# A change to a kernel

A Trainium2 kernel in Tile for eight cores. Each change is traced through the code before it is run; then its result is given, and at the end why.

## The inputs

From the reference program:

~~~python
D_MODEL = 2048
BATCH = 1
SEQ = 256
DEPTH = 1
CHUNK = 64
Q_BLOCK = 128
FOX_HEADS = 8
FOX_HEAD_DIM = 128
FOX_WIDTH = FOX_HEADS * FOX_HEAD_DIM
HG_HEADS = 8
HG_KEY_DIM = 128
HG_VAL_DIM = 128
HG_KW = HG_HEADS * HG_KEY_DIM
HG_VW = HG_HEADS * HG_VAL_DIM
PEER_HEADS = 8
PEER_NKEYS = 128
PEER_EXPERTS = PEER_NKEYS * PEER_NKEYS
PEER_DKEY = 256
PEER_HALF = PEER_DKEY // 2
PEER_TOPK = 16
PEER_TOK_BLOCK = 128
EPS = 1e-6
SPLIT_SIZES = (FOX_WIDTH, FOX_WIDTH, FOX_WIDTH, FOX_HEADS,
               HG_KW, HG_KW, HG_VW, HG_VW,
               D_MODEL, D_MODEL)
N_IN = sum(SPLIT_SIZES)
kernel_name = "fox_hgrn2_peer_gated_hybrid"
_drawn_inputs = setup_float32
def setup_float32(seed: int = 0) -> dict:
    key = jax.random.key(0)
    ks = jax.random.split(key, 16)
    f32 = jnp.float32
    nrm = lambda k, shape, s: (jax.random.normal(k, shape, f32) * s)
    return {
        "x": nrm(ks[0], (BATCH, SEQ, D_MODEL), 1.0),
        "norm1_g": 1.0 + nrm(ks[1], (DEPTH, D_MODEL), 0.02),
        "w_in": nrm(ks[2], (DEPTH, D_MODEL, N_IN), D_MODEL ** -0.5),
        "fox_f_bias": 2.0 + nrm(ks[3], (DEPTH, FOX_HEADS), 0.1),
        "hg_lb_logits": nrm(ks[4], (DEPTH + 1, HG_KW), 0.1),
        "hg_norm_g": 1.0 + nrm(ks[5], (DEPTH, HG_VW), 0.02),
        "w_a_up": nrm(ks[6], (DEPTH, FOX_WIDTH, D_MODEL), FOX_WIDTH ** -0.5),
        "w_b_up": nrm(ks[7], (DEPTH, HG_VW, D_MODEL), HG_VW ** -0.5),
        "w_o": nrm(ks[8], (DEPTH, D_MODEL, D_MODEL), D_MODEL ** -0.5),
        "norm2_g": 1.0 + nrm(ks[9], (DEPTH, D_MODEL), 0.02),
        "peer_wq": nrm(ks[10], (DEPTH, D_MODEL, PEER_HEADS * PEER_DKEY), D_MODEL ** -0.5),
        "peer_keys": nrm(ks[11], (DEPTH, PEER_HEADS, 2, PEER_NKEYS, PEER_HALF), PEER_HALF ** -0.5),
        "peer_u": nrm(ks[12], (DEPTH, PEER_EXPERTS, D_MODEL), D_MODEL ** -0.5),
        "peer_v": nrm(ks[13], (DEPTH, PEER_EXPERTS, D_MODEL), (PEER_HEADS * PEER_TOPK) ** -0.5),
        "norm_f_g": 1.0 + nrm(ks[14], (D_MODEL,), 0.02),
    }
def setup_float32(seed=0):
    import zlib
    import numpy as np
    out = dict(_drawn_inputs(seed))
    spreads = {}
    factors = {'norm1_g': 4.518,
     'fox_f_bias': 3.882,
     'hg_lb_logits': 8.0,
     'hg_norm_g': 21.357,
     'norm2_g': 64.0,
     'norm_f_g': 7.763}
    for name, (base, spread) in spreads.items():
        noise = np.random.default_rng([zlib.crc32(name.encode()), seed]).standard_normal(out[name].shape)
        drawn = base * np.exp(spread * noise) if base else spread * noise
        out[name] = __import__('jax').numpy.asarray(drawn.astype(out[name].dtype))
    for name, factor in factors.items():
        out[name] = (out[name] * factor).astype(out[name].dtype)
    return out
def setup_inputs():
    return {k: jnp.asarray(v).astype(jnp.bfloat16) for k, v in setup_float32(0).items()}
~~~

## The kernel

This version passes the check below. Parts that the changes do not touch are left out, as marked.

~~~python
from contextlib import ExitStack
import numpy as np
import ml_dtypes
import concourse.bass as bass
import concourse.tile as tile
from concourse import mybir
BF = mybir.dt.bfloat16
F32 = mybir.dt.float32
U8 = mybir.dt.uint8
U32 = mybir.dt.uint32
ALU = mybir.AluOpType
AF = mybir.ActivationFunctionType
AX = mybir.AxisListType
RG = [list(range(8))]
EPS = 1e-6
NEG = -1.0e30
S4, S8 = 24, 7
ALL = ("core_a", "core_b", "hbm")
def input_shard_spec():
    return {
        "hg_lb_logits": (None, ALL),
        "hg_norm_g": (None, ALL),
# ... lines 23 to 32 left out
def _tables():
    idx = np.arange(128)
    ident = np.eye(128)
    sel = np.zeros((128, 64))
    sel[idx, idx % 16] = 1
    sel[idx, 32 + 16 + idx % 16] = 1
    cm = np.where(idx[None] <= idx[:, None], 0.0, NEG)
    tri = (idx[:, None] <= idx[None]).astype(np.float32)
    cb = np.concatenate([ident, np.tile(idx[None], (128, 1)), cm, tri, sel], axis=1).astype(ml_dtypes.bfloat16)
# ... lines 42 to 49 left out
def kernel(tc, ins, outs):
    E = mybir.EngineType
    with tc.manual_schedule(engines={E.PE, E.Activation, E.DVE, E.SP, E.Pool}):
        _body(tc, ins, outs)
def _body(tc, ins, outs):
# ... lines 55 to 58 left out
    V, S, G, T = nc.vector, nc.scalar, nc.gpsimd, nc.tensor
    class Exchange:
        def __init__(self, dests):
            self.cm = tc.collective(replica_groups=RG, shared_outs=[d for d in dests], sems=len(dests))
            self.cc = self.cm.__enter__()
            self.n = 0
        def send(self, o, i, kind, pat, sizes=None):
            sem = self.cc.sems[self.n]
            self.n += 1
            inc = self.cc.remote_dma_broadcast_einops(o, i, remote_sem=sem, sizes=sizes, **{kind: pat})
            return sem, inc, o
        def wait(self, h):
            self.cc.wait_inc(h[0], h[1], acquire=[h[2]])
        def close(self):
            self.cm.__exit__(None, None, None)
    with ExitStack() as top:
        const = top.enter_context(tc.sbuf_pool(name="const", bufs=1))
        psum = top.enter_context(tc.psum_pool(name="psum", bufs=1))
        long = top.enter_context(tc.sbuf_pool(name="long", bufs=1))
        big = top.enter_context(tc.sbuf_pool(name="big", bufs=1))
        nbig = [0]
        def slot(shape, dt=BF, tag="s4", bufs=S4):
            nbig[0] += 1
            return big.tile(shape, dt, name=f"{tag}_{nbig[0]}", tag=tag, bufs=bufs)
        def s8(shape, dt=BF):
            return slot(shape, dt, "s8", S8)
        nps = [0]
        def ps(shape, dt=F32, tag="ps", bufs=6):
            nps[0] += 1
            return psum.tile(shape, dt, name=f"ps{nps[0]}", tag=tag, bufs=bufs)
        epa = ExitStack()
        pa = epa.enter_context(tc.sbuf_pool(name="pa", bufs=1, side="right"))
        cb = const.tile([128, 576], BF, name="cb")
        cu = pa.tile([128, 5, 128], U8, name="cu")
        ident, iota, cmask = (cb[:, i * 128 : i * 128 + 128] for i in range(3))
        sel = [cb[:, 512:544], cb[:, 544:576]]
        loads = []
        def ld(out, in_, win=0, after=None):
            h = nc.sync.dma_start(out=out, in_=in_)
            for name in ([loads[-win]] if win else []) + ([after.ins.name] if after is not None else []):
                tc.add_manual_dep(
                    h.ins, name,
                    mybir.DependencyInfo(mybir.DependencyClass.Sync, mybir.DependencyReason.DATA),
                    reason="bounds the loads in flight",
                )
            loads.append(h.ins.name)
# ... lines 105 to 108 left out
        g1n = pa.tile([16, 128], BF, name="g1n")
        S.dma_start(out=g1n[:], in_=ins["norm1_g"][0].rearrange("(k p) -> k p", p=128))
        ld(xn[:, 1, :], x0[128:256, :])
        lbl = pa.tile([128, 2], BF, name="lbl")
        S.dma_start(out=lbl[:], in_=ins["hg_lb_logits"][:, :].rearrange("l k -> k l"))
        fb = pa.tile([128, 1], BF, name="fb")
        S.dma_start(out=fb[:], in_=ins["fox_f_bias"][:, :].to_broadcast([128, 1]))
        pid = nc.sync.partition_id()
        w0 = ins["w_in"][0].rearrange("(k p) n -> p k n", p=128)
        W = {}
        def wload(name, off, stride, n, win=0):
            t = slot([128, 16, n]) if n == 128 else s8([128, 16, n])
            for h in range(1 if n < 256 else 2):
                ks = slice(0, 16) if n < 256 else slice(h * 8, h * 8 + 8)
                ld(t[:, ks, :], w0[:, ks, bass.ds(pid * stride + off, n)], win=win)
            W[name] = t
# ... lines 125 to 127 left out
        wfv = pa.tile([128, 16, 129], BF, name="w_fv")
# ... lines 129 to 134 left out
        gbc = pa.tile([128, 128], BF, name="gbc")
# ... lines 136 to 141 left out
        ld(wb[:], ins["w_b_up"][0].rearrange("(k p) n -> p k n", p=128), win=2)
        u0 = ins["peer_u"][0]
        v0 = ins["peer_v"][0]
        UN = {}
        PT = (1,)
        def uload(i, after=None):
            UN[i] = slot([128, 2048])
            u = u0[i * 128 : i * 128 + 128, :]
            if i not in PT:
                uv = u.rearrange("(m j) (a f) -> a j m f", m=4, a=4)
                for a in range(4):
                    ld(
                        UN[i][a * 32 : a * 32 + 32, :].rearrange("p (m f) -> p m f", m=4), uv[a],
                        win=0 if after is not None else 8, after=after if a == 0 else None,
                    )
            else:
                ld(UN[i][:], u, win=5 if i == 1 else 2, after=after)
        UT = {}
        def uhalf(i, g, act):
            if g == 0:
                UT[i] = slot([128, 16, 128])
            tp = ps([128, 8, 128], BF, tag="tr", bufs=2)
            un = UN[i][:].rearrange("p (q k) -> p k q", k=16)
            for k in range(8):
                T.transpose(tp[:, k, :], un[:, g * 8 + k], ident)
            if act:
                S.copy(UT[i][:, g * 8 : g * 8 + 8, :], tp[:])
            else:
                V.tensor_copy(UT[i][:, g * 8 : g * 8 + 8, :], tp[:])
        def ublocks(i):
            UT[i] = slot([128, 8, 128, 2])
            V.transpose(
                UT[i][:].rearrange("p k j s -> p (k j s)").bitcast(U32).rearrange("p (k m j) -> p m k j", k=8, m=4),
                UN[i][:].bitcast(U32).rearrange("p (m q k) -> p m k q", m=4, k=8),
            )
        def ut(i, k):
            return UT[i][:, k, :] if i in PT else UT[i][:, k // 2, :, k % 2]
        xo = long.tile([128, 2, 256], BF, name="xo")
        g2 = long.tile([128, 2], BF, name="g2")
        kn = long.tile([128, 2, 128], BF, name="kn")
        oaA = slot([128, 8, 256])
        obA = slot([128, 8, 256])
        mgA = [slot([128, 8, 256]) for _ in range(2)]
        hiA = [slot([128, 8, 256]) for _ in range(2)]
        ssA = long.tile([8, 256], F32, name="ssA")
        x1A = long.tile([128, 8, 64], BF, name="x1A")
        X1 = Exchange([oaA[:], obA[:], mgA[0][:], mgA[1][:], hiA[0][:], hiA[1][:], ssA[:], x1A[:]])
        neghalf = const.tile([128, 2], F32, name="neghalf")
        G.memset(neghalf[:], -0.5)
        onesf = const.tile([128, 128], F32, name="onesf")
        G.memset(onesf[:], 1.0)
        ones = const.tile([128, 1], BF, name="ones")
        G.memset(ones[:], 1.0)
        one_t = pa.tile([128, 256], F32, name="one_t")
        G.memset(one_t[:], 1.0)
        AT = pa.tile([128, 3, 128], BF, name="AT")
        G.memset(AT[:], 0.0)
        identf = const.tile([128, 128], F32, name="identf")
        G.tensor_copy(identf[:], ident)
        trif = pa.tile([128, 128], F32, name="trif")
        G.tensor_copy(trif[:], cb[:, 384:512])
        ident2 = const.tile([128, 128], BF, name="ident2")
        iota8 = const.tile([128, 128, 8], BF, name="iota8")
        S.preload_act_table_set("sigmoid_and_others")
        junk = slot([128, 2048])
        ss1 = pa.tile([128, 2], F32, name="ss1")
        for tt in range(2):
            S.activation(junk[:], xn[:, tt, :], AF.Square, accum_out=ss1[:, tt : tt + 1])
        g1p = ps([128, 16], BF)
        g1T = pa.tile([128, 16], F32, name="g1T")
        hT = s8([128, 16, 256])
        ms1 = pa.tile([128, 2], F32, name="ms1")
        rstd = pa.tile([128, 2], F32, name="rstd")
        for tt in range(2):
# ... lines 216 to 232 left out
        lbd = pa.tile([128, 1], F32, name="lbd")
        V.tensor_tensor(lbd[:], lbl[:, 0:1], lbl[:, 1:2], ALU.subtract)
        lb = pa.tile([128, 1], F32, name="lb")
        S.activation(lb[:], lbd[:], AF.Sigmoid)
        oml = pa.tile([128, 1], F32, name="oml")
        V.tensor_scalar(oml[:], lb[:], -1.0, 1.0, ALU.mult, ALU.add)
        noml = pa.tile([128, 1], F32, name="noml")
        V.tensor_scalar(noml[:], lb[:], 1.0, None, ALU.subtract)
        fbf = pa.tile([128, 1], F32, name="fbf")
        V.tensor_copy(fbf[:], fb[:])
        def z_cols(w, c0=0):
            p = ps([128, 256])
            for k in range(16):
                T.matmul(p[:], lhsT=w[:, k, c0 : c0 + 128], rhs=hT[:, k, :], start=k == 0, stop=k == 15)
            return p
        def z_rows(w, n):
            p = ps([128, 2, n])
            for tt in range(2):
                for k in range(16):
                    T.matmul(
                        p[:, tt, :], lhsT=hT[:, k, tt * 128 : tt * 128 + 128], rhs=w[:, k, :n],
                        start=k == 0, stop=k == 15,
                    )
            return p
        phf = ps([128, 256])
        rstdh = pa.tile([128, 2], F32, name="rstdh")
        dg = pa.tile([128, 2, 128], F32, name="dg")
# ... lines 260 to 268 left out
        rbc = pa.tile([128, 256], F32, name="rbc")
        V.tensor_copy(rbc[:], rbp[:])
        zhf = pa.tile([128, 256], F32, name="zhf")
        V.tensor_tensor(zhf[:], phf[:], rbc[:], ALU.mult)
        sgf = pa.tile([128, 256], F32, name="sgf")
# ... lines 274 to 276 left out
        fg = pa.tile([128, 256], F32, name="fg")
        V.tensor_scalar(fg[:], sgf[:], oml[:], lb[:], ALU.mult, ALU.add)
        kin = pa.tile([128, 256], F32, name="kin")
        V.tensor_scalar(kin[:], sgf[:], noml[:], oml[:], ALU.mult, ALU.add)
        p = z_cols(W["hq"])
        zhq = pa.tile([128, 256], F32, name="zhq")
        V.tensor_tensor(zhq[:], p[:], rbc[:], ALU.mult)
        sgq = pa.tile([128, 256], F32, name="sgq")
        S.activation(sgq[:], zhq[:], AF.Sigmoid)
        S.preload_act_table_set("natural_log_exp_and_others")
        logf = pa.tile([128, 256], F32, name="logf")
        S.activation(logf[:], fg[:], AF.Ln)
        b = pa.tile([128, 256], F32, name="b")
        V.tensor_tensor_scan(b[:], one_t[:], logf[:], 0.0, ALU.mult, ALU.add)
        th = {}
        def gate_z(nme, ct):
            if nme not in th:
                th[nme] = (
                    slot([128, 2, 256], F32, "s2", 4),
                    slot([128, 2, 256], F32, "s2", 4),
                )
            p = z_cols(W[nme], ct * 128)
            V.tensor_tensor(th[nme][0][:, ct, :], p[:], rbc[:], ALU.mult)
        def gate_t(nme, ct):
            z, t = th[nme]
            S.activation(t[:, ct, :], z[:, ct, :], AF.Tanh, scale=0.5)
# ... lines 303 to 305 left out
        zf = pa.tile([128, 2], F32, name="zf")
        V.tensor_tensor(zf[:], pfv[:, :, 128], rstd[:], ALU.mult)
        V.tensor_scalar(zf[:], zf[:], fbf[:], None, ALU.add)
        az = pa.tile([128, 2], F32, name="az")
# ... lines 310 to 312 left out
        zneg = pa.tile([128, 2], F32, name="zneg")
        V.tensor_scalar(zneg[:], zf[:], -1.0, 0.0, ALU.mult, ALU.max)
        qin = pa.tile([128, 256], F32, name="qin")
        G.tensor_tensor(qin[:], zhq[:], sgq[:], ALU.mult)
        G.tensor_copy(iota8[:], iota.unsqueeze(2).to_broadcast([128, 128, 8]))
        fv = pa.tile([128, 2, 128], BF, name="fv")
        for tt in range(2):
            S.activation(fv[:, tt, :], pfv[:, tt, 0:128], AF.Copy, scale=rstd[:, tt : tt + 1])
        nlf = pa.tile([128, 2], F32, name="nlf")
        nlb = pa.tile([128, 2, 128], F32, name="nlb")
        LV = (128, 64, 32, 16, 8)
        DE = s8([128, 7, 256], F32)
        EE = s8([128, 7, 256], F32)
        XX = slot([128, 7, 256])
        def blk(ap, h):
            return ap.rearrange("p (n s h) -> p n s h", s=2, h=h)
# ... lines 329 to 350 left out
        qT = pa.tile([128, 256], BF, name="qT")
# ... lines 352 to 359 left out
        kT = pa.tile([128, 256], BF, name="kT")
        V.scalar_tensor_tensor(kT[:], p[:], 128.0**-0.5, rbc[:], ALU.mult, ALU.mult)
        SP = ps([128, 384])
# ... lines 363 to 384 left out
        for tt in (1, 0):
            n = 128 * (tt + 1)
            nm = pa.tile([128, 1], F32, name=f"nm{tt}")
            V.tensor_reduce(nm[:], spv[tt], axis=AX.X, op=ALU.max, negate=True)
            pes[tt] = pa.tile([128, 256], F32, name=f"pe{tt}")
            lss[tt] = pa.tile([128, 1], F32, name=f"ls{tt}")
            S.activation(pes[tt][:, :n], spv[tt], AF.Exp, bias=nm[:], accum_out=lss[tt][:])
        def score(m):
            V.copy_predicated(AT[:, 0:2, :], cu[:, m, :].unsqueeze(1).to_broadcast([128, 2, 128]), pl0[:, 0:2, :] if m == 4 else pls[m // 2][:, m % 2])
        score(0)
        score(1)
        for tt in (1, 0):
            n = 128 * (tt + 1)
            rl = pa.tile([128, 1], F32, name=f"rl{tt}")
            V.reciprocal(rl[:], lss[tt][:])
            nms[tt] = pa.tile([128, 256], BF, name=f"pn{tt}")
# ... lines 401 to 403 left out
        pT = pa.tile([128, 3, 128], BF, name="pT")
        ptp = ps([128, 3, 128], BF, tag="tr", bufs=2)
        for tt in (1, 0):
            for kt in range(tt + 1):
                T.transpose(ptp[:, tt + kt, :], nms[tt][:, kt * 128 : kt * 128 + 128], ident)
        V.tensor_copy(pT[:], ptp[:])
        score(4)
        V.tensor_copy(AT[:, 2, :], pl0[:, 2, :])
        hv = pa.tile([128, 2, 128], BF, name="hv")
        for tt in range(2):
            V.tensor_scalar(hv[:, tt, :], phi[:, tt, :], rstd[:, tt : tt + 1], None, ALU.mult)
        def z_hg(tt):
            p = ps([128, 128])
            for k in range(16):
                T.matmul(
                    p[:], lhsT=hT[:, k, tt * 128 : tt * 128 + 128], rhs=W["hg"][:, k, :],
                    start=k == 0, stop=k == 15,
                )
            return p
# ... lines 423 to 427 left out
        oa = pa.tile([128, 256], BF, name="oa")
# ... lines 429 to 431 left out
        thg = pa.tile([128, 2, 128], F32, name="thg")
        zg = pa.tile([128, 2, 128], F32, name="zg")
        gs = pa.tile([128, 2, 128], F32, name="gs")
        for tt in range(2):
# ... lines 436 to 441 left out
        sso = pa.tile([128, 2], F32, name="sso")
        for tt in range(2):
            S.activation(junk[:, :128], po[:, tt, :], AF.Square, accum_out=sso[:, tt : tt + 1])
        V.tensor_scalar(sso[:], sso[:], 1.0 / 128, EPS, ALU.mult, ALU.add)
        ro = pa.tile([128, 2], F32, name="ro")
        G.tensor_tensor(ro[:], sso[:], neghalf[:], ALU.pow)
        ob = pa.tile([128, 2, 128], BF, name="ob")
        obp = ps([128, 256], BF, tag="tr", bufs=2)
        for tt in range(2):
            V.scalar_tensor_tensor(gs[:, tt, :], thg[:, tt, :], 1.0, zg[:, tt, :], ALU.add, ALU.mult)
            V.scalar_tensor_tensor(ob[:, tt, :], po[:, tt, :], ro[:, tt : tt + 1], gs[:, tt, :], ALU.mult, ALU.mult)
        gate_t("ga", 0)
# ... lines 454 to 456 left out
        for tt in range(2):
            T.transpose(obp[:, tt * 128 : tt * 128 + 128], ob[:, tt, :], ident)
        obT = pa.tile([128, 256], BF, name="obT")
# ... lines 460 to 469 left out
        gate_t("gb", 1)
        X1.wait(h_oa)
        X1.wait(h_ob)
        def up(w, oA, ct):
            p = ps([128, 256])
            for r in range(8):
                T.matmul(
                    p[:], lhsT=w[:, r, ct * 128 : ct * 128 + 128], rhs=oA[:, r, :],
                    start=r == 0, stop=r == 7,
                )
            return p
        h_mg, m1 = [], []
        for ct in range(2):
            m1.append(pa.tile([128, 256], F32, name=f"m1{ct}"))
            p = up(wa, oaA, ct)
            V.scalar_tensor_tensor(m1[ct][:], th["ga"][1][:, ct, :], 1.0, p[:], ALU.add, ALU.mult)
        for ct in range(2):
            m2 = pa.tile([128, 256], F32, name=f"m2{ct}")
            p = up(wb, obA, ct)
            V.scalar_tensor_tensor(m2[:], th["gb"][1][:, ct, :], 1.0, p[:], ALU.add, ALU.mult)
            mg = pa.tile([128, 256], BF, name=f"mg{ct}")
# ... lines 491 to 496 left out
        for h in h_mg:
            X1.wait(h)
        g2h = long.tile([128, 2], F32, name="g2h")
        V.tensor_scalar(g2h[:], g2[:], 0.5, None, ALU.mult)
        wq = s8([128, 16, 256])
        wqv = ins["peer_wq"][0].rearrange("(p k) n -> p k n", k=16)
        for h in range(2):
            ld(wq[h * 64 : h * 64 + 64], wqv[h * 64 : h * 64 + 64], after=mg_done if h == 0 else None)
        pb = top.enter_context(tc.sbuf_pool(name="pb", bufs=1, side="right", reuse_waits="tile"))
        x1s = pb.tile([128, 8, 64], BF, name="x1s")
        sq = pb.tile([128, 2, 256], BF, name="sq")
        px, h_hi = [ps([128, 256]) for _ in range(2)], []
        def residual(dt):
            for tt in range(2):
                T.matmul(
                    px[dt][:, tt * 128 : tt * 128 + 128], lhsT=xo[:, tt, dt:256:2], rhs=ident2[:],
                    start=False, stop=False,
                )
        def wo_part(dt, ct):
            for r in range(8):
                T.matmul(
                    px[dt][:], lhsT=wo[:, ct * 8 + r, dt:256:2], rhs=mgA[ct][:, r, :],
                    start=ct == 0 and r == 0, stop=ct == 1 and r == 7,
                )
        def x1_out(dt):
            hi = pb.tile([128, 256], BF, name=f"hi{dt}")
            hi_done = V.tensor_scalar(hi[:], px[dt][:], g2h[:, dt : dt + 1], None, ALU.mult)
            S.activation(sq[:, dt, :], px[dt][:], AF.Square, scale=0.5)
            h_hi.append(X1.send(hiA[dt][:], hi[:], "repeat", "R (i k) f -> S (R i) k f", {"k": 8}))
            V.tensor_scalar(
                x1s[:].rearrange("p s (d t r) -> p d t s r", d=2, t=2)[:, dt],
                px[dt][:].rearrange("p (t s r) -> p t s r", t=2, s=8),
                0.5, None, ALU.mult,
            )
            return hi_done
# ... lines 532 to 544 left out
        ssr = pb.tile([1, 256], F32, name="ssr")
# ... lines 546 to 548 left out
        for h in (*h_hi, h_ss, h_x1):
            X1.wait(h)
        X1.close()
        kTk = long.tile([128, 2, 128], BF, name="kTk")
# ... lines 553 to 556 left out
        qh = pb.tile([128, 2, 256], BF, name="qh")
        ql = pb.tile([128, 2, 256], BF, name="ql")
# ... lines 559 to 573 left out
        gf = pb.tile([32, 2048], BF, name="gf")
        ld(gf[:], ins["norm_f_g"][None, :].to_broadcast([32, 2048]))
        Vt = {}
        def vload(i, h):
            if h == 0:
                Vt[i] = slot([128, 2048])
            c = slice(h * 1024, h * 1024 + 1024)
            ld(Vt[i][:, c], v0[i * 128 : i * 128 + 128, c], win=3)
        for i in range(3):
            vload(i, 0)
        rt = pb.tile([128, 96], BF, name="rt")
        GR = s8([128, 2, 8, 256])
        Gr = [GR[:, t] for t in range(2)]
        FO = s8([128, 2, 2048])
        rcv = [pb.tile([128, 2, 512], BF, name=f"rcv{dc}") for dc in range(3)]
        rl0 = pb.tile([128, 512], BF, name="rl0")
        rl1 = [pb.tile([128, 256], BF, name=f"rl1{h}") for h in range(2)]
        rfA = pb.tile([128, 2, 1], F32, name="rfA")
        X2 = Exchange(
            [rt[:], Gr[0], Gr[1]]
            + [rcv[dc][:].rearrange("p a b -> p (a b)") for dc in range(3)]
            + [rl0[:], rl1[0][:], rl1[1][:]]
            + [FO[:, :, c : c + 256] for c in range(0, 2048, 256)]
            + [rfA[:]]
        )
        r2tp = ps([128, 2])
        for tt in range(2):
            T.matmul(r2tp[:, tt : tt + 1], lhsT=ssA[:, tt * 128 : tt * 128 + 128], rhs=onesf[:8, 0:1], start=True, stop=True)
        r2t = pb.tile([128, 2], F32, name="r2t")
# ... lines 603 to 605 left out
        for tt in range(2):
# ... lines 607 to 612 left out
        d2 = pb.tile([128, 2, 128], F32, name="d2")
        for tt in range(2):
            G.tensor_scalar(d2[:, tt, :], identf[:], r2t[:, tt : tt + 1], None, ALU.mult)
        r2b = pb.tile([128, 256], F32, name="r2b")
        rsrc = pb.tile([16, 8, 96], BF, name="rsrc")
        R = [dict() for _ in range(2)]
        def rt_tile(name, shape, dt=F32):
            for tt in range(2):
                R[tt][name] = pb.tile(shape, dt, name=f"{name}{tt}")
        rt_tile("sc", [128, 2, 128])
        rt_tile("mx", [128, 2, 16])
        rt_tile("mi", [128, 2, 16], U32)
        rt_tile("s2", [128, 2, 128])
        rt_tile("mif", [128, 2, 16], BF)
        rt_tile("cand", [128, 16, 16])
        rt_tile("bv", [128, 16])
        rt_tile("pos", [128, 16], U32)
        rt_tile("cd2", [128, 256])
        rt_tile("ab", [128, 2, 16], U32)
        rt_tile("abf", [128, 2, 16], BF)
        rt_tile("nm", [128, 1])
        rt_tile("ge", [128, 16])
# ... lines 635 to 638 left out
        def route():
# ... lines 640 to 674 left out
            def places(c, e):
                for tt in range(2):
                    e.tensor_tensor(
                        R[tt][f"oh{c}"][:],
                        iota[:, :16].unsqueeze(1).to_broadcast([128, 16, 16]),
                        R[tt]["abf"][:, c, :].unsqueeze(2).to_broadcast([128, 16, 16]),
                        ALU.is_equal,
                    )
            def picked(c, tt, e):
                oh = R[tt][f"oh{c}"]
                e.tensor_tensor(oh[:], oh[:], R[tt]["mif"][:, c, :].unsqueeze(1).to_broadcast([128, 16, 16]), ALU.mult)
            def indices(c, tt):
                with nc.allow_low_precision(reason="integers up to 127"):
                    V.tensor_reduce(R[tt]["pk"][:, c, :], R[tt][f"oh{c}"][:], axis=AX.X, op=ALU.add)
# ... lines 689 to 712 left out
            for tt in range(2):
# ... lines 714 to 719 left out
                )
            X2.wait(X2.send(rt[:], rsrc[:], "rearrange", "R p S f -> S (R p) f"))
            yield
            OJ = s8([128, 4, 128, 8])
            OI = s8([128, 4, 128, 8])
            Gs = s8([128, 2, 8, 256])
            def bc(j, q):
                return rt[:, j * 32 + q * 8 : j * 32 + q * 8 + 8].unsqueeze(1).to_broadcast([128, 128, 8])
            def onehot(t, j, q):
                V.tensor_tensor(t[:, q], iota8[:], bc(j, q), ALU.is_equal)
            def weigh(q, e):
                e.tensor_tensor(OI[:, q], OI[:, q], bc(2, q), ALU.mult)
            def gates(h):
                gsv = Gs[:, h].rearrange("p s (i r) -> p r s i", r=16)
                for g in range(4):
                    gp = ps([128, 4, 128])
                    for j in range(4):
                        t = h * 16 + g * 4 + j
                        T.matmul(
                            gp[:, j, :], lhsT=OJ[:, t // 8, :, t % 8], rhs=OI[:, t // 8, :, t % 8],
                            start=True, stop=True,
                        )
                    S.copy(gsv[:, g * 4 : g * 4 + 4].rearrange("p t s i -> p t (s i)"), gp[:])
                X2.wait(X2.send(Gr[h], Gs[:, h], "rearrange", "R p S f -> S p R f"))
            for q in range(2):
                onehot(OJ, 1, q)
                onehot(OI, 0, q)
                weigh(q, V)
            yield
            gates(0)
            yield
            onehot(OI, 0, 2)
            weigh(2, G)
# ... lines 753 to 756 left out
            yield
            onehot(OJ, 1, 3)
            yield
            gates(1)
            yield
        steps = route()
        H = s8([128, 16, 256])
        hz = {}
        def hid(i, ks):
            i2, ii = divmod(i, 2)
            if i not in hz:
                hz[i] = hz[i - 1] if ii else ps([128, 2, 256])
            p = hz[i]
            for k in ks:
                T.matmul(
                    p[:, ii, :], lhsT=ut(i, k), rhs=hiA[k % 2][:, k // 2, :],
                    start=k == 0, stop=k == 15,
                )
        zs = {}
        def hid_scale(i2):
            zs[i2] = slot([128, 2, 256], F32, "s2", 4)
            r2v = r2b[:].unsqueeze(1).to_broadcast([128, 2, 256])
            if i2 < 6:
                S.copy(zs[i2][:], hz[i2 * 2][:])
                G.tensor_tensor(zs[i2][:], zs[i2][:], r2v, ALU.mult)
            else:
                V.tensor_tensor(zs[i2][:], hz[i2 * 2][:], r2v, ALU.mult)
        def hid_act(i2):
            S.activation(H[:, i2 * 2 : i2 * 2 + 2, :], zs[i2][:], AF.Gelu_apprx_tanh)
        A = s8([128, 16, 256])
        hv5 = H[:].rearrange("p i (t q r) -> p t i q r", t=2, q=8)
        av5 = A[:].rearrange("p i (t q r) -> p t i q r", t=2, q=8)
        def gate(t, i0, n):
            isl = slice(i0, i0 + n)
            grv = Gr[t].rearrange("p q (i r) -> p i q r", r=16)
            V.tensor_tensor(av5[:, t, isl], hv5[:, t, isl], grv[:, isl], ALU.mult)
        def step():
            next(steps, None)
        mid = {9: [None], 13: [None]}
        plan = {
            0: [2, 3, None, 4, 5], 1: [None, 6], 2: [7], 3: [None, 8, 9, None], 9: [10, 11, 12, 13], 10: [None, 14],
            13: [15, None], 14: [None, None], 15: [None],
        }
        def run_plan(qs):
            for q in qs:
                if q is None:
                    step()
                else:
                    ublocks(q)
        step()
        for i in range(16):
            if i + 1 in PT:
                uhalf(i + 1, 0, True)
            hid(i, range(8))
# ... lines 811 to 834 left out
            if i == 14:
                gate(0, 8, 4)
        hid_act(7)
        for _ in steps:
            pass
        gate(0, 12, 2)
        gate(0, 14, 2)
        gate(1, 0, 4)
        gate(1, 4, 4)
        gate(1, 8, 4)
        gate(1, 12, 4)
        ssf = pb.tile([32, 8], F32, name="ssf")
        fj = pb.tile([32, 256], BF, name="fj")
        rf = pb.tile([32, 1], F32, name="rf")
        def resid(dc):
            pp = [ps([32, 256]) for _ in range(2)]
            for h in range(2):
                for dt in range(2):
                    T.matmul(
                        pp[h][:].rearrange("p (c d) -> p d c", d=2)[:, dt],
                        lhsT=x1A[:, dc * 2 + h, dt * 32 : dt * 32 + 32], rhs=ident, start=dt == 0, stop=False,
                    )
            return pp
        def vpart(tt, c0, n):
            p = ps([128, n])
            for i in range(16):
                T.matmul(
                    p[:], lhsT=A[:, i, tt * 128 : tt * 128 + 128], rhs=Vt[i][:, c0 : c0 + n],
                    start=i == 0, stop=i == 15,
                )
            return p
        def total(pp, h, tt, src):
            T.matmul(pp[h][:], lhsT=sel[tt], rhs=src, start=False, stop=tt == 1)
        def norm_out(pp, dc, hs):
            fins = {h: slot([32, 256], BF, "fin", 4) for h in hs}
            def square(h):
                S.activation(fj[:], pp[h][:], AF.Square, accum_out=ssf[:, dc * 2 + h : dc * 2 + h + 1])
            def scale(h):
                V.tensor_tensor(fins[h][:], pp[h][:], gf[:, dc * 512 + h * 256 : dc * 512 + h * 256 + 256], ALU.mult)
            if len(hs) == 2:
                square(0)
                scale(1)
                square(1)
                scale(0)
            else:
                square(hs[0])
                scale(hs[0])
            for h in hs:
                c = dc * 512 + h * 256
                done.append(
                    X2.send(FO[:, :, c : c + 256], fins[h][:], "repeat", "R (t p) f -> S (R p) t f", {"t": 2})
                )
        def a2a(dst, src):
            X2.wait(X2.send(dst, src, "rearrange", "R (S p) f -> S (R p) f"))
        done = []
        def finish(dc):
            pp = resid(dc)
            for h in range(2):
                for t2 in range(2):
                    total(pp, h, t2, rcv[dc][:, t2, h * 256 : h * 256 + 256])
            norm_out(pp, dc, (0, 1))
        snd = [slot([128, 2, 512], BF, "s2", 4) for _ in range(3)]
        for tt, dc in ((0, 0), (0, 1), (1, 0), (1, 1), (0, 2), (1, 2)):
            p = vpart(tt, dc * 512, 512)
            if tt == 0:
                V.tensor_copy(snd[dc][:, tt, :], p[:])
            else:
                S.copy(snd[dc][:, tt, :], p[:])
                a2a(rcv[dc][:].rearrange("p a b -> p (a b)"), snd[dc][:].rearrange("p a b -> p (a b)"))
            if dc == 2:
                finish(tt)
        s0 = slot([128, 2, 512], BF, "s2", 4)
        p = vpart(0, 1536, 512)
        V.tensor_copy(s0[:, 0, :], p[:])
        finish(2)
        a2a(rl0[:], s0[:, 0, :])
        pp = resid(3)
        p = vpart(1, 1536, 256)
        V.tensor_copy(s0[:, 1, 0:256], p[:])
        a2a(rl1[0][:], s0[:, 1, 0:256])
        p = vpart(1, 1792, 256)
        V.tensor_copy(s0[:, 1, 256:512], p[:])
        a2a(rl1[1][:], s0[:, 1, 256:512])
        for h in range(2):
            total(pp, h, 0, rl0[:, h * 256 : h * 256 + 256])
        for h in range(2):
            total(pp, h, 1, rl1[h][:])
            norm_out(pp, 3, (h,))
        V.tensor_reduce(rf[:], ssf[:], axis=AX.X, op=ALU.add)
        V.tensor_scalar(rf[:], rf[:], 1.0 / 2048, EPS, ALU.mult, ALU.add)
        G.tensor_tensor(rf[:], rf[:], neghalf[:32, :1], ALU.pow)
        done.append(X2.send(rfA[:], rf[:], "repeat", "R (t p) f -> S (R p) t f", {"t": 2}))
        for h in done:
            X2.wait(h)
        X2.close()
        ov = outs[0][0].rearrange("(t p) d -> p t d", p=128)
        OO = s8([128, 2, 2048])
        for tt in range(2):
            for h in range(2):
                c = slice(h * 1024, h * 1024 + 1024)
                if tt + h < 2:
                    V.tensor_scalar(OO[:, tt, c], FO[:, tt, c], rfA[:, tt, :], None, ALU.mult)
                else:
                    S.activation(OO[:, tt, c], FO[:, tt, c], AF.Copy, scale=rfA[:, tt, :])
                nc.sync.dma_start(out=ov[:, tt, c], in_=OO[:, tt, c])
~~~

## The check

Each version is built for the chip and then run in the instruction-level simulator with its race detector on. The run must end, and the outputs must be finite and agree with the reference within bounds. A version can fail by a data race, a semaphore race, a deadlock, NaN or inf, wrong values, a read of memory that it has not written, or a refusal by the build. The simulator fills memory that was never written with NaN and refuses most reads of bytes that still belong to an earlier tile. Tile gives a tile its slot at its first write; tiles of one tag take their slots in the order in which the code first writes them, while other ready work may be reordered; a deadlock over slots is found when the kernel is built.

## Change 1, to the kernel above

~~~diff
--- before.py
+++ after.py
@@ -7,6 +7,7 @@
 BF = mybir.dt.bfloat16
 F32 = mybir.dt.float32
 U8 = mybir.dt.uint8
+U16 = mybir.dt.uint16
 U32 = mybir.dt.uint32
 ALU = mybir.AluOpType
 AF = mybir.ActivationFunctionType
@@ -58,13 +59,15 @@
     cu_d = nc.inline_tensor(cu_np, name="tab_cu")
     V, S, G, T = nc.vector, nc.scalar, nc.gpsimd, nc.tensor
     class Exchange:
-        def __init__(self, dests):
-            self.cm = tc.collective(replica_groups=RG, shared_outs=[d for d in dests], sems=len(dests))
+        def __init__(self, dests, sems):
+            self.cm = tc.collective(replica_groups=RG, shared_outs=dests, sems=sems)
             self.cc = self.cm.__enter__()
             self.n = 0
-        def send(self, o, i, kind, pat, sizes=None):
-            sem = self.cc.sems[self.n]
+        def sem(self):
             self.n += 1
+            return self.cc.sems[self.n - 1]
+        def send(self, o, i, kind, pat, sizes=None, sem=None):
+            sem = sem or self.sem()
             inc = self.cc.remote_dma_broadcast_einops(o, i, remote_sem=sem, sizes=sizes, **{kind: pat})
             return sem, inc, o
         def wait(self, h):
@@ -73,7 +76,8 @@
             self.cm.__exit__(None, None, None)
     with ExitStack() as top:
         const = top.enter_context(tc.sbuf_pool(name="const", bufs=1))
-        psum = top.enter_context(tc.psum_pool(name="psum", bufs=1))
+        eps_ = ExitStack()
+        psum = eps_.enter_context(tc.psum_pool(name="psum", bufs=1))
         long = top.enter_context(tc.sbuf_pool(name="long", bufs=1))
         big = top.enter_context(tc.sbuf_pool(name="big", bufs=1))
         nbig = [0]
@@ -83,7 +87,7 @@
         def s8(shape, dt=BF):
             return slot(shape, dt, "s8", S8)
         nps = [0]
-        def ps(shape, dt=F32, tag="ps", bufs=6):
+        def ps(shape, dt=F32, tag="ps", bufs=8):
             nps[0] += 1
             return psum.tile(shape, dt, name=f"ps{nps[0]}", tag=tag, bufs=bufs)
         epa = ExitStack()
@@ -143,7 +147,7 @@
         u0 = ins["peer_u"][0]
         v0 = ins["peer_v"][0]
         UN = {}
-        PT = (1,)
+        PT = ()
         def uload(i, after=None):
             UN[i] = slot([128, 2048])
             u = u0[i * 128 : i * 128 + 128, :]
@@ -160,7 +164,7 @@
         def uhalf(i, g, act):
             if g == 0:
                 UT[i] = slot([128, 16, 128])
-            tp = ps([128, 8, 128], BF, tag="tr", bufs=2)
+            tp = ps([128, 8, 128], BF)
             un = UN[i][:].rearrange("p (q k) -> p k q", k=16)
             for k in range(8):
                 T.transpose(tp[:, k, :], un[:, g * 8 + k], ident)
@@ -185,7 +189,7 @@
         hiA = [slot([128, 8, 256]) for _ in range(2)]
         ssA = long.tile([8, 256], F32, name="ssA")
         x1A = long.tile([128, 8, 64], BF, name="x1A")
-        X1 = Exchange([oaA[:], obA[:], mgA[0][:], mgA[1][:], hiA[0][:], hiA[1][:], ssA[:], x1A[:]])
+        X1 = Exchange([oaA[:], obA[:], mgA[0][:], mgA[1][:], hiA[0][:], hiA[1][:], ssA[:], x1A[:]], 8)
         neghalf = const.tile([128, 2], F32, name="neghalf")
         G.memset(neghalf[:], -0.5)
         onesf = const.tile([128, 128], F32, name="onesf")
@@ -402,7 +406,7 @@
         score(2)
         score(3)
         pT = pa.tile([128, 3, 128], BF, name="pT")
-        ptp = ps([128, 3, 128], BF, tag="tr", bufs=2)
+        ptp = ps([128, 3, 128], BF)
         for tt in (1, 0):
             for kt in range(tt + 1):
                 T.transpose(ptp[:, tt + kt, :], nms[tt][:, kt * 128 : kt * 128 + 128], ident)
@@ -446,7 +450,7 @@
         ro = pa.tile([128, 2], F32, name="ro")
         G.tensor_tensor(ro[:], sso[:], neghalf[:], ALU.pow)
         ob = pa.tile([128, 2, 128], BF, name="ob")
-        obp = ps([128, 256], BF, tag="tr", bufs=2)
+        obp = ps([128, 256], BF)
         for tt in range(2):
             V.scalar_tensor_tensor(gs[:, tt, :], thg[:, tt, :], 1.0, zg[:, tt, :], ALU.add, ALU.mult)
             V.scalar_tensor_tensor(ob[:, tt, :], po[:, tt, :], ro[:, tt : tt + 1], gs[:, tt, :], ALU.mult, ALU.mult)
@@ -571,8 +575,8 @@
             V.tensor_tensor(ql[:, c, :], pq[c][:], qh[:, c, :], ALU.subtract)
         for i in range(8, 16):
             uload(i)
-        gf = pb.tile([32, 2048], BF, name="gf")
-        ld(gf[:], ins["norm_f_g"][None, :].to_broadcast([32, 2048]))
+        gf = pb.tile([32, 2050], BF, name="gf")
+        ld(gf[:, :2048], ins["norm_f_g"][None, :].to_broadcast([32, 2048]))
         Vt = {}
         def vload(i, h):
             if h == 0:
@@ -584,18 +588,10 @@
         rt = pb.tile([128, 96], BF, name="rt")
         GR = s8([128, 2, 8, 256])
         Gr = [GR[:, t] for t in range(2)]
-        FO = s8([128, 2, 2048])
-        rcv = [pb.tile([128, 2, 512], BF, name=f"rcv{dc}") for dc in range(3)]
-        rl0 = pb.tile([128, 512], BF, name="rl0")
-        rl1 = [pb.tile([128, 256], BF, name=f"rl1{h}") for h in range(2)]
-        rfA = pb.tile([128, 2, 1], F32, name="rfA")
-        X2 = Exchange(
-            [rt[:], Gr[0], Gr[1]]
-            + [rcv[dc][:].rearrange("p a b -> p (a b)") for dc in range(3)]
-            + [rl0[:], rl1[0][:], rl1[1][:]]
-            + [FO[:, :, c : c + 256] for c in range(0, 2048, 256)]
-            + [rfA[:]]
-        )
+        FO = s8([128, 2, 2050])
+        PIECES = [(t, dc, 512) for t in range(2) for dc in range(4)][:-1] + [(1, 3, 256), (1, 4, 256)]
+        rcv = {(t, dc): pb.tile([128, n], BF, name=f"rcv{t}{dc}") for t, dc, n in PIECES}
+        X2 = Exchange([rt[:], Gr[0], Gr[1]] + [r[:] for r in rcv.values()] + [FO[:, t, :] for t in range(2)], 14)
         r2tp = ps([128, 2])
         for tt in range(2):
             T.matmul(r2tp[:, tt : tt + 1], lhsT=ssA[:, tt * 128 : tt * 128 + 128], rhs=onesf[:8, 0:1], start=True, stop=True)
@@ -624,10 +620,12 @@
         rt_tile("mi", [128, 2, 16], U32)
         rt_tile("s2", [128, 2, 128])
         rt_tile("mif", [128, 2, 16], BF)
-        rt_tile("cand", [128, 16, 16])
         rt_tile("bv", [128, 16])
         rt_tile("pos", [128, 16], U32)
-        rt_tile("cd2", [128, 256])
+        cands = pb.tile([128, 4, 256], F32, name="cands")
+        for tt in range(2):
+            R[tt]["cand"] = cands[:, tt, :].rearrange("p (a b) -> p a b", a=16)
+            R[tt]["cd2"] = cands[:, 2 + tt, :]
         rt_tile("ab", [128, 2, 16], U32)
         rt_tile("abf", [128, 2, 16], BF)
         rt_tile("nm", [128, 1])
@@ -732,7 +730,7 @@
             def gates(h):
                 gsv = Gs[:, h].rearrange("p s (i r) -> p r s i", r=16)
                 for g in range(4):
-                    gp = ps([128, 4, 128])
+                    gp = ps([128, 4, 128], tag="v" if h else "ps", bufs=4 if h else 8)
                     for j in range(4):
                         t = h * 16 + g * 4 + j
                         T.matmul(
@@ -740,13 +738,13 @@
                             start=True, stop=True,
                         )
                     S.copy(gsv[:, g * 4 : g * 4 + 4].rearrange("p t s i -> p t (s i)"), gp[:])
-                X2.wait(X2.send(Gr[h], Gs[:, h], "rearrange", "R p S f -> S p R f"))
+                return X2.send(Gr[h], Gs[:, h], "rearrange", "R p S f -> S p R f")
             for q in range(2):
                 onehot(OJ, 1, q)
                 onehot(OI, 0, q)
                 weigh(q, V)
             yield
-            gates(0)
+            X2.wait(gates(0))
             yield
             onehot(OI, 0, 2)
             weigh(2, G)
@@ -754,12 +752,25 @@
             onehot(OI, 0, 3)
             weigh(3, G)
             onehot(OJ, 1, 2)
-            yield
             onehot(OJ, 1, 3)
             yield
-            gates(1)
+            h = gates(1)
+            yield
+            X2.wait(h)
             yield
         steps = route()
+        XR = cands[:32].rearrange("p a b -> p (a b)").bitcast(BF)
+        def rows_of_x():
+            xt = slot([128, 2, 512], BF, "s2", 4)[:, 0, :]
+            V.transpose(
+                xt.rearrange("p (k c d) -> p k d c", k=8, d=2),
+                x1A[:].rearrange("p k (d t) -> p k d t", d=2),
+            )
+            for a in range(4):
+                ld(
+                    XR.rearrange("p (k a f) -> p a k f", k=8, a=4)[:, a],
+                    xt[a * 32 : a * 32 + 32, :].rearrange("p (k f) -> p k f", k=8),
+                )
         H = s8([128, 16, 256])
         hz = {}
         def hid(i, ks):
@@ -794,15 +805,18 @@
             next(steps, None)
         mid = {9: [None], 13: [None]}
         plan = {
-            0: [2, 3, None, 4, 5], 1: [None, 6], 2: [7], 3: [None, 8, 9, None], 9: [10, 11, 12, 13], 10: [None, 14],
-            13: [15, None], 14: [None, None], 15: [None],
+            0: [2, 3, None, 4, 5], 1: [None, 6], 2: [7], 3: [None, 8, 9, None, 10], 9: [11, 12, 13, "x"], 10: [None, 14],
+            13: [15, None],
         }
         def run_plan(qs):
             for q in qs:
                 if q is None:
                     step()
+                elif q == "x":
+                    rows_of_x()
                 else:
                     ublocks(q)
+        ublocks(1)
         step()
         for i in range(16):
             if i + 1 in PT:
@@ -835,105 +849,114 @@
             if i == 14:
                 gate(0, 8, 4)
         hid_act(7)
-        for _ in steps:
-            pass
+        S.preload_act_table_set("sqrt_and_others")
         gate(0, 12, 2)
         gate(0, 14, 2)
-        gate(1, 0, 4)
-        gate(1, 4, 4)
-        gate(1, 8, 4)
-        gate(1, 12, 4)
-        ssf = pb.tile([32, 8], F32, name="ssf")
-        fj = pb.tile([32, 256], BF, name="fj")
-        rf = pb.tile([32, 1], F32, name="rf")
-        def resid(dc):
-            pp = [ps([32, 256]) for _ in range(2)]
-            for h in range(2):
-                for dt in range(2):
-                    T.matmul(
-                        pp[h][:].rearrange("p (c d) -> p d c", d=2)[:, dt],
-                        lhsT=x1A[:, dc * 2 + h, dt * 32 : dt * 32 + 32], rhs=ident, start=dt == 0, stop=False,
-                    )
-            return pp
+        eps_.close()
+        psum = top.enter_context(tc.psum_pool(name="psumv", bufs=1))
+        ssf = pb.tile([32, 2, 5], F32, name="ssf")
+        fj = R[0]["s2"][:32].rearrange("p a b -> p (a b)").bitcast(BF)
+        rest = pb.tile([32, 2], F32, name="rest")
+        std = pb.tile([32, 2], F32, name="std")
+        fo_sem = [X2.sem() for _ in range(2)]
+        fo_inc = [0, 0]
+        def width(dc):
+            return 512 if dc < 3 else 256
+        def col(dc):
+            return dc * 512 if dc < 4 else 1792
         def vpart(tt, c0, n):
-            p = ps([128, n])
+            p = ps([128, 512], tag="v", bufs=4)
             for i in range(16):
                 T.matmul(
-                    p[:], lhsT=A[:, i, tt * 128 : tt * 128 + 128], rhs=Vt[i][:, c0 : c0 + n],
+                    p[:, :n], lhsT=A[:, i, tt * 128 : tt * 128 + 128], rhs=Vt[i][:, c0 : c0 + n],
                     start=i == 0, stop=i == 15,
                 )
             return p
-        def total(pp, h, tt, src):
-            T.matmul(pp[h][:], lhsT=sel[tt], rhs=src, start=False, stop=tt == 1)
-        def norm_out(pp, dc, hs):
-            fins = {h: slot([32, 256], BF, "fin", 4) for h in hs}
-            def square(h):
-                S.activation(fj[:], pp[h][:], AF.Square, accum_out=ssf[:, dc * 2 + h : dc * 2 + h + 1])
-            def scale(h):
-                V.tensor_tensor(fins[h][:], pp[h][:], gf[:, dc * 512 + h * 256 : dc * 512 + h * 256 + 256], ALU.mult)
-            if len(hs) == 2:
-                square(0)
-                scale(1)
-                square(1)
-                scale(0)
+        def vout(tt, dc, n):
+            p = vpart(tt, col(dc), n)
+            t = slot([128, 2, 512], BF, "s2", 4)[:, 0, :n]
+            S.copy(t, p[:, :n])
+            return X2.send(rcv[tt, dc][:], t, "rearrange", "R (S p) f -> S (R p) f")
+        def finish(tt, dc, src, second=None):
+            n = width(dc)
+            cs = slice(col(dc), col(dc) + n)
+            fin = slot([32, 514], BF, "fin", 3)
+            sq = ssf[:, tt, dc : dc + 1]
+            if second is None:
+                pp = ps([32, n], tag="sum", bufs=2)
+                T.matmul(pp[:], lhsT=sel[tt], rhs=src, start=True, stop=True)
+                t = slot([128, 2, 256], F32, "s2", 4)[:32].rearrange("p a b -> p (a b)")[:, :n]
+                V.tensor_tensor(t, pp[:], XR[:, cs], ALU.add)
+                S.activation(fj[:, :n], t, AF.Square, accum_out=sq)
+                V.tensor_tensor(fin[:, :n], t, gf[:, cs], ALU.mult)
             else:
-                square(hs[0])
-                scale(hs[0])
-            for h in hs:
-                c = dc * 512 + h * 256
-                done.append(
-                    X2.send(FO[:, :, c : c + 256], fins[h][:], "repeat", "R (t p) f -> S (R p) t f", {"t": 2})
-                )
-        def a2a(dst, src):
-            X2.wait(X2.send(dst, src, "rearrange", "R (S p) f -> S (R p) f"))
-        done = []
-        def finish(dc):
-            pp = resid(dc)
-            for h in range(2):
-                for t2 in range(2):
-                    total(pp, h, t2, rcv[dc][:, t2, h * 256 : h * 256 + 256])
-            norm_out(pp, dc, (0, 1))
-        snd = [slot([128, 2, 512], BF, "s2", 4) for _ in range(3)]
-        for tt, dc in ((0, 0), (0, 1), (1, 0), (1, 1), (0, 2), (1, 2)):
-            p = vpart(tt, dc * 512, 512)
-            if tt == 0:
-                V.tensor_copy(snd[dc][:, tt, :], p[:])
-            else:
-                S.copy(snd[dc][:, tt, :], p[:])
-                a2a(rcv[dc][:].rearrange("p a b -> p (a b)"), snd[dc][:].rearrange("p a b -> p (a b)"))
-            if dc == 2:
-                finish(tt)
-        s0 = slot([128, 2, 512], BF, "s2", 4)
-        p = vpart(0, 1536, 512)
-        V.tensor_copy(s0[:, 0, :], p[:])
-        finish(2)
-        a2a(rl0[:], s0[:, 0, :])
-        pp = resid(3)
-        p = vpart(1, 1536, 256)
-        V.tensor_copy(s0[:, 1, 0:256], p[:])
-        a2a(rl1[0][:], s0[:, 1, 0:256])
-        p = vpart(1, 1792, 256)
-        V.tensor_copy(s0[:, 1, 256:512], p[:])
-        a2a(rl1[1][:], s0[:, 1, 256:512])
-        for h in range(2):
-            total(pp, h, 0, rl0[:, h * 256 : h * 256 + 256])
-        for h in range(2):
-            total(pp, h, 1, rl1[h][:])
-            norm_out(pp, 3, (h,))
-        V.tensor_reduce(rf[:], ssf[:], axis=AX.X, op=ALU.add)
-        V.tensor_scalar(rf[:], rf[:], 1.0 / 2048, EPS, ALU.mult, ALU.add)
-        G.tensor_tensor(rf[:], rf[:], neghalf[:32, :1], ALU.pow)
-        done.append(X2.send(rfA[:], rf[:], "repeat", "R (t p) f -> S (R p) t f", {"t": 2}))
-        for h in done:
-            X2.wait(h)
-        X2.close()
+                for q in second:
+                    T.matmul(q[:], lhsT=sel[tt], rhs=src, start=False, stop=True)
+                S.activation(fj[:, :n], second[0][:], AF.Square, accum_out=sq)
+                V.tensor_tensor(fin[:, :n], second[1][:], gf[:, cs], ALU.mult)
+            rows = slice(tt * 16, tt * 16 + 16)
+            if dc == 4:
+                S.activation(
+                    std[:, tt : tt + 1], sq, AF.Sqrt, bias=rest[:, tt : tt + 1], scale=1.0 / 2048
+                )
+                V.reciprocal(fin[:, n : n + 2].bitcast(F32), std[:, tt : tt + 1])
+                n += 2
+            if dc == 3:
+                V.tensor_reduce(rest[:, tt : tt + 1], ssf[:, tt, 0:4], axis=AX.X, op=ALU.add)
+                V.tensor_scalar(rest[:, tt : tt + 1], rest[:, tt : tt + 1], 1.0 / 2048, EPS, ALU.mult, ALU.add)
+            fo_inc[tt] += X2.send(
+                FO[:, tt, col(dc) : col(dc) + n].bitcast(U16), fin[rows, :n].bitcast(U16), "repeat", "R p f -> S (R p) f", sem=fo_sem[tt]
+            )[1]
         ov = outs[0][0].rearrange("(t p) d -> p t d", p=128)
         OO = s8([128, 2, 2048])
-        for tt in range(2):
-            for h in range(2):
-                c = slice(h * 1024, h * 1024 + 1024)
-                if tt + h < 2:
-                    V.tensor_scalar(OO[:, tt, c], FO[:, tt, c], rfA[:, tt, :], None, ALU.mult)
+        def out(tt):
+            rf = FO[:, tt, 2048:2050].bitcast(F32)
+            for k, (c0, c1) in enumerate(((0, 512), (512, 1280), (1280, 2048))):
+                if k < 2:
+                    V.tensor_scalar(OO[:, tt, c0:c1], FO[:, tt, c0:c1], rf, None, ALU.mult)
                 else:
-                    S.activation(OO[:, tt, c], FO[:, tt, c], AF.Copy, scale=rfA[:, tt, :])
-                nc.sync.dma_start(out=ov[:, tt, c], in_=OO[:, tt, c])
+                    S.activation(OO[:, tt, c0:c1], FO[:, tt, c0:c1], AF.Copy, scale=rf)
+                nc.sync.dma_start(out=ov[:, tt, c0:c1], in_=OO[:, tt, c0:c1])
+        def arrived(tt):
+            X2.wait((fo_sem[tt], fo_inc[tt], FO[:, tt, :]))
+        step()
+        h = vout(0, 0, 512)
+        step()
+        X2.wait(h)
+        step()
+        h = vout(0, 1, 512)
+        for g in range(4):
+            gate(1, g * 4, 4)
+        finish(0, 0, rcv[0, 0][:])
+        X2.wait(h)
+        h = vout(0, 2, 512)
+        finish(0, 1, rcv[0, 1][:])
+        X2.wait(h)
+        h = vout(0, 3, 512)
+        finish(0, 2, rcv[0, 2][:])
+        X2.wait(h)
+        h = vout(1, 0, 512)
+        finish(0, 3, rcv[0, 3][:, 0:256])
+        finish(0, 4, rcv[0, 3][:, 256:512])
+        X2.wait(h)
+        h = vout(1, 1, 512)
+        finish(1, 0, rcv[1, 0][:])
+        arrived(0)
+        X2.wait(h)
+        h = vout(1, 2, 512)
+        finish(1, 1, rcv[1, 1][:])
+        X2.wait(h)
+        out(0)
+        h = vout(1, 3, 256)
+        finish(1, 2, rcv[1, 2][:])
+        X2.wait(h)
+        second = [ps([32, 256], tag="last", bufs=2) for _ in range(2)]
+        for q in second:
+            T.matmul(q[:], lhsT=ident[:32, :32], rhs=XR[:, 1792:2048], start=True, stop=False)
+        h = vout(1, 4, 256)
+        finish(1, 3, rcv[1, 3][:])
+        X2.wait(h)
+        finish(1, 4, rcv[1, 4][:], second)
+        arrived(1)
+        X2.close()
+        out(1)
~~~

### Trace

1. Hunks in order.
 - U16 alias.
 - `Exchange` takes an explicit semaphore count; `send` can reuse a semaphore.
 - PSUM pool moves to its own stack `eps_`; tag `ps` goes 6 to 8 and `tr` disappears.
 - `PT = ()`; block 1 goes through `ublocks`.
 - `gf` becomes [32,2050], `FO` [128,2,2050]. `rcv` becomes eight tiles, X2 has 14 semaphores, and `rfA` and the old landing tiles go.
 - `cand`/`cd2` become views of `cands`.
 - `gates(1)` uses PSUM tag `v`; its wait moves to a later step.
 - `rows_of_x` builds `XR` over `cands`; `plan` changes.
 - The tail is rewritten: pool `psumv`, tags `v` 4, `sum` 2, `last` 2, Sqrt statistics, U16 sends, per-half outputs.

2. PSUM space. Old: `ps` 6 + `tr` 2 = 8 banks. New: `ps` 8, each tile at most 2 KiB ([128,4,128] F32 = 2048 bytes). `psumv`: 4 + 2 + 2 = 8. Both fill PSUM exactly, and `eps_.close()` precedes the new pool, so they do not coexist.

3. Does `ps` resolve to the new pool? `psum` is a closure variable of `_body`, rebound in the same function by `psum = top.enter_context(...)`, so `ps` and `gates` see `psumv` afterwards. `eps_` is not entered in `top`, but is closed explicitly. Tag `v` is used by `gates(1)`, so its step must run after the rebinding.

4. Count steps. Is `gates(1)` reached only after `eps_.close()`? The yields visible at the end: after the rt send (Y1), after q 0,1 (Y2), after gates(0) (Y3), one after `onehot(OJ,1,2)` (removed), after `onehot(OJ,1,3)`, after gates(1), after wait. Earlier yields lie in hidden lines 640–712. Old None entries: initial 1; plan 0:1, 1:1, 3:2, 10:1, 13:1, 14:2, 15:1; mid 9:1, 13:1; that is 12, then a drain loop. New: initial 1; plan 0:1, 1:1, 3:2, 10:1, 13:1; mid 2; that is 9, and three tail steps give 12. One yield was dropped and one added (split of gates(1) from its wait), so the total is unchanged. In the old order, if the 12 steps consume the generator, step 12 runs past the final yield or reaches it.

5. Place them backwards. If old step 12 ended at the last yield (after gates(1)), then gates(1) was step 12, `onehot(OJ,1,3)` step 11, q3/OJ2 step 10. New: tail steps 10, 11, 12. Under that alignment step 10 runs both q=2,3 remainder, step 11 gates(1), step 12 its wait. The tail fits it: `step(); h=vout(0,0); step(); X2.wait(h); step()`. If instead an earlier alignment holds, the first tail step runs gates(1), the second waits, the third ends. The tail then uses `gate(1, ...)` after the third step, so both alignments place Gr[1]'s arrival before its use. A `gates(1)` in step 9 would use tag `v` in the old full pool; the hidden lines decide this, but tag `v` shows the intent that it falls after the switch.

6. Semaphores on X2. New sends: rt, Gr0, Gr1 = 3; `vout` pieces (0,0..3), (1,0..2), (1,3), (1,4) = 9; `fo_sem` 2. Total 14, matching the count. `PIECES`: two times four minus the last plus two = 9 `rcv` tiles, so step 1's eight is corrected to nine. `X2.sem()` is taken after some sends, and no index exceeds 13. All ranks trace identical code, so the numbering agrees.

7. Does `sem or self.sem()` misfire? A semaphore handle with falsy value would take another index and exceed 14. The printed lines show an object from `cc.sems`; nothing shows it to be falsy.

8. Shared `fo_sem`: five sends for each half; one wait on the summed increments: `fo_inc[0]` after finish(0,0..4) before `arrived(0)`; `fo_inc[1]` after finish(1,0..4) before `arrived(1)`. Can different increments meet the wait early? The Trainium skill warns that an intermediate count with shared semaphores names no particular transfer; here the wait demands the complete total of every transfer, so nothing remains to stand in.

9. FO destination: `[d for d in dests]` includes `FO[:, t, :]` as two shared outputs; sends write subranges of each. Columns: dc 0..3 at 0, 512, 1024, 1536 with widths 512, 512, 512, 256; dc 4 at 1792, n = 256+2 = 258, ending at 2050. Shape: `fin[rows]` is 16 rows, pattern "R p f -> S (R p) f" gives 8×16 = 128. Source rows 16·tt..; bytes 16..31 are a DMA source, so no compute-engine start-partition constraint. U16 bitcast carries the fp32 reciprocal bits intact.

10. `fin[:, n:n+2].bitcast(F32)` at n=256: 512 bytes, 4-aligned; the row is 1028 bytes. `FO[:, tt, 2048:2050]` starts at tt·4100+4096, a multiple of 4. FO size: 2·2050·2 = 8200 bytes against s8's [128,16,256] BF = 8192. Tag s8 grows from 8192 to 8200 bytes (or whatever padding) times 7. Padding of 32 B per partition would give 8224, growth 224 bytes. Is there another offset? Removed from pb: rcv 3×2048, rl0 1024, rl1 1024, old total 8 KiB; new nine tiles: 7×1024+2×512 = 8192, equal. Fin: 4×512 = 2048 becomes 3×1028 (about 3168 padded), growth about 1 KiB. `fj` 512 and `rfA` are removed; cands equals 2×(1024+1024). Small growth; the total cannot be formed.

11. `sel[tt]` selects token p%16 into rows 0–15 (tt=0, columns 0..15) or 16–31. cb columns 512+32+16 = tt=1 rows 16–31. Thus for tt=0, `pp` rows 16–31 are zeros, written by the matmul. In `finish` rows 16–31 of t hold x only; for std they are finite positive. `ssf[:, tt, dc]` is written on all 32 rows. `rest` sums 0:4, dc=3 before dc=4. Sum 1/2048·(Σ first four)+EPS as bias, plus sq/2048, gives the whole mean square, then Sqrt, reciprocal. Correct.

12. `finish(0,3, rcv[0,3][:,0:256])` and `finish(0,4, [..256:512])`: col(3)=1536 and col(4)=1792, matching vout(0,3,512) from 1536. `rcv[1,4]` is width 256. Correct.

13. XR values. x1A is [128 (t/d?), 8, 64] with free (d t): the old residual used lhsT = x1A[:, k, dt*32:+32] and identity, giving [32 tokens, 128 c] at column k·256 + c·2 + dt. New: `V.transpose` of 32×32 blocks: input p (k d t32), output viewed p k d c with storage (k c d). Block (a,k,d): output partition a*32+t, index c32, value x1A[a*32+c, k, d, t]; stored at k·64 + c·2 + d, width 8·64 = 512. The DMA moves partitions a*32.. to XR columns k·256 + a·64 + f, where f = 2c+d: column k·256 + 2(32a+c)+d. Matches. XR: cands[:32] 4·256 F32 = 4096 B = 2048 BF. Correct.

14. Does XR clobber live `cand`/`cd2`? They are used in hidden lines before the rt send. `rows_of_x` is at plan 9 and steps by then number 6 or 7; Tile tracks writes over the same tile `cands` and orders the DMA after earlier readers in program order. If routing uses of cands followed, values would break, but gates(0) must precede gate(0, ...) at i≈14, consistent with routing finished by then. The xt slot tag `s2` has 4 buffers, released after four loads.

15. `fj` = R[0]["s2"][:32], 256 F32 = 512 BF, dead after routing. `t` and `second` paths: the `second` q starts with `ident[:32,:32]` × XR[:, 1792:2048], start=True, then `sel` with start=False: K=32 then K=128, same 32 output rows, own bank. Two copies let S and V read different banks.

16. Manual schedule and queue order: `finish(1,0)` before `arrived(0)`; `out(0)` after. Deadlock over slots? `fin` has 3 buffers; a slot frees when its send has read it; `s2` 4 buffers: vout t and finish t alternate, each released after its send or its S and V uses. `v` 4 banks: vout 1, gates(1) 4 tiles, freed by S.copy. The first vout comes between, each sequentially consumed. `hid_act` reads zs before. OO is the s8 slot: s8 tiles in order, xn, W["ga"], W["gb"], hT, DE, EE, wo, wq, GR, FO, H, OJ, OI, Gs, A, OO. The eighth after OO's predecessor is 7 back: live at the end are FO, GR, OJ, OI, Gs, H, A = 7, and OO needs one of them freed.

17. Is OO's first write before the release? `out(0)` follows gates(1) and gate(1), after which OJ, OI, GR die. GR and FO are shared outputs of X2, but the old OO followed `X2.close()`, whereas the new one precedes it. OJ and OI are ordinary and finish with gates(1), so a slot is free without X2 closing.

18. Sqrt with gelu finished: `preload` follows hid_act(7); later Square and Copy are filler functions, and the left-out remainder adds none. `S.activation` bias is [32,1] F32 with matching partitions. The DVE adds read one PSUM input each. `V.transpose` on bf16 32×32 blocks is legal.

19. Weighing: no printed line shows a fault. The riskiest new access is XR over `cands`, closed by tile-tracked ordering and the column map in step 13; next is the alignment of `gates(1)` with the pool change, which rests partly on unseen yields but balances at twelve. The forecast is a pass, with SBUF growth and the step alignment as residual risk.

Verdict before the run: it passes the check (chance of passing: 71 in 100).

### Result

The version passed the check.

## Why change 1 passed

A near version produced NaN or inf:

~~~text
concourse.bass_interp.WorkerFailure: Worker process crashed during simulation: 1 (exit code 1)
Worker 1 raised bass_rust.NonfiniteError: fin_102_1692 has 1 nan elements, 0.02422480620155039%
~~~

From that version to this one (the hunks that bear on the fault; 8 others are left out):

~~~diff
--- before.py
+++ after.py
@@ -8,4 +8,5 @@
 F32 = mybir.dt.float32
 U8 = mybir.dt.uint8
+U16 = mybir.dt.uint16
 U32 = mybir.dt.uint32
 ALU = mybir.AluOpType
@@ -898,5 +906,5 @@
                 V.tensor_scalar(rest[:, tt : tt + 1], rest[:, tt : tt + 1], 1.0 / 2048, EPS, ALU.mult, ALU.add)
             fo_inc[tt] += X2.send(
-                FO[:, tt, col(dc) : col(dc) + n], fin[rows, :n], "repeat", "R p f -> S (R p) f", sem=fo_sem[tt]
+                FO[:, tt, col(dc) : col(dc) + n].bitcast(U16), fin[rows, :n].bitcast(U16), "repeat", "R p f -> S (R p) f", sem=fo_sem[tt]
             )[1]
         ov = outs[0][0].rearrange("(t p) d -> p t d", p=128)
~~~

The easiest place to break was the last piece of `finish`. `V.reciprocal(fin[:, n : n + 2].bitcast(F32), ...)` stores an fp32 number in two bf16 columns of `fin`, and the same send carries those columns with the piece. In the near version the send read them as bf16: `fin[rows, :n]`. The low half of an fp32 number can be any 16-bit pattern, and some patterns are bf16 NaNs.

The message fits this send. One element at 0.02422480620155039% means 4128 elements, which is 16 rows times 258 columns. That is `fin[rows, :n]` at `dc == 4` after `n += 2`; the other pieces have 256 or 512 columns. The NaN is likely a low half, since the high half is a finite number's truncation. The message does not name the column.

The passing line, `fin[rows, :n].bitcast(U16)` with the same view on `FO`, moves the bits as integers, which have no NaN. The receiver restores them with `FO[:, tt, 2048:2050].bitcast(F32)`.

The rule is inferred from the message: the simulator's finiteness check goes by the dtype of the view through which an operand is read. The kernel before the change sent fp32 statistics through the fp32 tile `rfA`, so the case could not arise. Since a copy moves bits, the near version would likely be harmless on a chip (not run). Eight hunks between the two versions are left out, so the printed lines do not show whether the near version already had the XR rewrite.

The trace in hindsight. The forecast was right. Step 9 came nearest: "U16 bitcast carries the fp32 reciprocal bits intact". It did not say that the bf16 view would trip the finiteness check, and step 19 named XR as the riskiest access instead.

Step 14, "steps by then number 6 or 7", comes to 6: before "x" there are 1 + 1 + 1 + 2 = 5 steps, and 6 with `mid[9]`, which runs first. Step 9, "bytes 16..31", is false: `fin[rows]` selects partitions 16 to 31. Step 1's "eight tiles" is nine, as step 6 corrects. Step 9 also quotes `[d for d in dests]`, which the change removes: the new line passes `shared_outs=dests`.

Steps 4, 5 and 14 rested on left-out lines of `route` and the loop. The pass settles, for the simulator, the step alignment, the pool switch, the space and the reuse of `cands`.

To carry over. When a change packs fp32 bits into a bf16 tile and sends them, check that the transfer views them as an integer type, because the simulator tests for NaN in the dtype of the view through which the bytes are read.
